# A change to a kernel

A Trainium2 kernel in raw Bass. Each change is traced through the code before it is run; then its result is given, and at the end why.

## The inputs

From the reference program:

~~~python
D_MODEL = 1024
BATCH = 1
SEQ = 512
DEPTH = 1
DEC_BATCH = 8
DEC_SEQ = 4
PAST_LEN = 4096
PAGE_SIZE = 128
HEAD_DIM = 64
NSA_HEADS = 8
NSA_KV_GROUPS = 2
NSA_REP = NSA_HEADS // NSA_KV_GROUPS
NSA_N_BRANCH = 3
CMP_BLOCK = 32
CMP_STRIDE = 16
CMP_SPAN = CMP_BLOCK // CMP_STRIDE
CMP_HIDDEN = 128
SEL_BLOCK = 64
N_SEL = 16
NSA_WINDOW = 512
BLOCKS_PER_PAGE = PAGE_SIZE // SEL_BLOCK
DIL_CONFIGS = ((128, 1), (512, 4), (2048, 16))
N_DIL_GROUPS = 3
DIL_HEADS = 8
SGU_CHUNK = 128
SGU_GROUPS = 8
SGU_WIDTH = SGU_GROUPS * HEAD_DIM
D_FF = 4 * D_MODEL
N_BRANCHES = 3
NSA_Q_W = NSA_HEADS * HEAD_DIM
NSA_KV_W = NSA_KV_GROUPS * HEAD_DIM
DIL_W = DIL_HEADS * HEAD_DIM
COL_SPLITS = (NSA_Q_W, 2 * NSA_N_BRANCH * NSA_KV_W, NSA_N_BRANCH * NSA_HEADS, 3 * N_DIL_GROUPS * DIL_W, 2 * SGU_WIDTH, N_BRANCHES * D_MODEL)
D_IN = sum(COL_SPLITS)
SPLIT_POINTS = tuple(int(c) for c in np.cumsum(COL_SPLITS)[:-1])
BLOCK_Q = 128
SEL_Q_BLOCK = 32
FORCED_SCORE = 1e4
RMS_EPS = 1e-6
~~~

The reference program's inputs, by name, type and shape:

~~~text
x_prompt: float32 [1, 512, 1024]
x_sample: float32 [8, 4, 1024]
cache_cmp_kv: float32 [320, 1, 128, 2, 2, 64]
cache_sel_kv: float32 [320, 1, 128, 2, 2, 64]
cache_win_kv: float32 [8, 1, 512, 2, 2, 64]
cache_dil1_kv: float32 [8, 1, 128, 2, 8, 64]
cache_dil2_kv: float32 [8, 1, 512, 2, 8, 64]
cache_dil3_kv: float32 [8, 1, 2048, 2, 8, 64]
page_table: int32 [8, 32]
norm_mix_g: float32 [1, 1024]
w_in: float32 [1, 1024, 10008]
cmp_pe: float32 [1, 2, 32, 64]
cmp_w1: float32 [1, 2, 2048, 128]
cmp_b1: float32 [1, 2, 128]
cmp_w2: float32 [1, 2, 128, 64]
sgu_ln_g: float32 [1, 512]
sgu_ln_b: float32 [1, 512]
sgu_w: float32 [1, 8, 128, 128]
sgu_b: float32 [1, 8, 128]
w_branch_a: float32 [1, 512, 1024]
w_branch_b: float32 [1, 512, 1024]
w_branch_c: float32 [1, 512, 1024]
w_out: float32 [1, 1024, 1024]
norm_mlp_g: float32 [1, 1024]
w_up: float32 [1, 1024, 4096]
w_down: float32 [1, 4096, 1024]
norm_final_g: float32 [1024]
~~~

## The kernel

This version passes the check below. Parts that the changes do not touch are left out, as marked.

~~~python
from contextlib import ExitStack
import numpy as np
import concourse.bass as bass
from concourse import mybir
F32 = mybir.dt.float32
I32 = mybir.dt.int32
ALU = mybir.AluOpType
ACT = mybir.ActivationFunctionType
AX = mybir.AxisListType
P = 128
D = 1024
KD = D // P
SEQ = 512
B = 8
S = 4
NS = B * S
NT = SEQ + NS
HT = NT // 2
# ... lines 19 to 22 left out
DH = 64
G = 2
R = 4
SCALE = DH ** -0.5
# ... lines 27 to 37 left out
GELU_C = 0.7978845608028654
GELU_A = 0.044715
RMS_EPS = 1e-6
LN_EPS = 1e-5
RING = 9
UNIT = KD * P
# ... lines 44 to 47 left out
C_EPS = C_ONE + P
# ... lines 49 to 67 left out
def shape_constants():
# ... lines 69 to 73 left out
    for at, d in ((C_MC, 1), (C_M4, 4), (C_M16, 16)):
# ... lines 75 to 85 left out
    at = np.arange(P)
# ... lines 87 to 108 left out
    r[:, R_SGU:R_SGU + NS] = (b[:, None] == (np.arange(NS) // S)[None, :]) & (
        s[:, None] <= (np.arange(NS) % S)[None, :])
    return c, r
U_V = 0
U_U = U_V + 4
# ... lines 114 to 120 stand in the diff
def weight_stream(w_in, w_a, w_b, w_c, w_out, w_up, w_down):
    w = np.zeros((N_UNITS, P, UNIT), np.float32)
    def cols(m, c):
        return m[:, c].reshape(-1, P, len(c)).transpose(1, 0, 2)
    def unit(u, m, c):
        w[u].reshape(P, KD, P)[:, :, :len(c)] = cols(m, c)
# ... lines 127 to 132 left out
    at = 1304 + 4608
# ... lines 134 to 136 left out
    for i in range(4):
        w[U_V + i] = v[:, 2 * i:2 * i + 2].reshape(P, UNIT)
    for p in range(4):
        for n in range(9):
            unit(U_DIL + 9 * p + n, w_in, 1304 + n * 512 + P * p + np.arange(P))
# ... lines 142 to 157 stand in the diff
        unit(U_UP + j, w_up, P * j + np.arange(P))
    for j in range(8):
        m = cols(w_down, P * j + np.arange(P))
# ... lines 161 to 184 left out
class Chain:
    def __init__(self, eng, sem):
        self.eng, self.sem, self.n, self.base, self.per = eng, sem, 0, 0, 0
    def on(self, eng):
        self.eng = eng
        return self
    def link(self, ins):
        self.n += 1
        ins.then_inc(self.sem, 1)
        self.wait()
    def count(self, ins):
        self.n += 1
        ins.then_inc(self.sem, 1)
    def wait(self):
        at = self.base + self.n
        hold(self.eng, self.sem, at)
    def enter(self, turn, per):
        self.start, self.per, self.base = self.n, per, turn * per
# ... lines 203 to 206 left out
        self.base = 0
MET = [None, 32]
def hold(eng, sem, value):
    if not isinstance(value, int):
        eng.wait_ge(*MET)
    eng.wait_ge(sem, value)
def trunk(nc, t):
    ctx = ExitStack()
    with ctx:
        def sb(name, shape, stack=ctx, dt=F32):
            return stack.enter_context(nc.sbuf_tensor(name, shape, dt))
        def sem(name):
            return ctx.enter_context(nc.semaphore(name))
        banks = [ctx.enter_context(nc.psum_tensor(f"bank{i}", [P, 512], F32)) for i in range(8)]
# ... lines 221 to 223 left out
        hT = sb("hT", [P, KD, NT])
        oaT = sb("oaT", [P, R, NT])
        obT = sb("obT", [P, 4, NT])
        ocT = sb("ocT", [P, 4, NT])
# ... lines 228 to 230 left out
        bgate = sb("bgate", [P, 2, 3])
        ident = con[:, C_ID:C_ID + P]
        ones = con[:, C_ONE:C_ONE + P]
# ... lines 234 to 240 stand in the diff
        def ring_slot(wr, u):
            return wr[:, u % RING, :]
        class Track:
            put = 0
        bulk = [("dil3", b) for b in range(B)] + [("dil2", b) for b in range(B)] \
            + [("dil1", b) for b in range(B)] + [("win", b) for b in range(B)]
        sent = {"n": 0}
        def bulk_copies(eng, n):
            for name, b in bulk[sent["n"]:sent["n"] + n]:
                src, dst = t["cache_" + name], t["new_" + name]
                w, c = src.shape[1], src.shape[2]
                n_el = (w - S) * c
                if sent["n"] and sent["n"] % 2 == 0:
                    eng.wait_ge(sm["bulk_done"], 16 * sent["n"])
# ... lines 255 to 262 left out
        def load_units(sp, wr, u0, n):
            for u in range(u0, u0 + n):
                if u >= RING:
                    sp.wait_ge(sm["w_used"], u - RING + 1)
                sp.dma_start(ring_slot(wr, u), t["w"][u]).then_inc(w_landed[u % RING], 16)
        def unit_landed(eng, u, turn=0, per=0):
# ... lines 269 to 280 left out
        xk = sb("xk", [P, KD * NT], pc)
        xT = xk[:, :].rearrange("p (k q) -> p k q", k=KD)
# ... lines 283 to 286 left out
        p1 = ExitStack()
# ... lines 288 to 339 left out
        def rms_act(act, ch, src, sqb, n, rstd, squares=True):
# ... lines 341 to 798 left out
        def att_dve(dve, ch, turn, base, widths, nsa, masks, gate=None):
# ... lines 800 to 871 left out
        s_xa = sem("chunk_joined")
# ... lines 873 to 1185 left out
        s_dr = sem("dil_tile_copied")
# ... lines 1187 to 1303 left out
        for gg in range(2):
# ... lines 1305 to 1308 left out
        for gg in range(2):
# ... lines 1310 to 1317 left out
        p4 = ExitStack()
# ... lines 1319 to 1325 left out
        imp = sb("imp", [P, NSEG + 1], p4)
        score = [sb(f"score{i}", [P, NB], p4) for i in range(2)]
        part = sb("part", [P, NB], p4)
        best = sb("best", [P, 8], p4)
# ... lines 1330 to 1335 stand in the diff
        LQ = GB * 3 * 136
        lq = [w1f[:, LQ * i:LQ * i + LQ].rearrange("p (j g c) -> p j g c", j=GB, g=3)
# ... lines 1338 to 1343 stand in the diff
        s_w = sem("window_scores_ready")
        s_wr = sem("window_scores_read")
        s_s = sem("sel_scores_ready")
        s_sr = sem("sel_scores_read")
        s_a = sem("cmp_scores_ready")
# ... lines 1349 to 1352 left out
        s_imr = sem("importance_read")
# ... lines 1354 to 1368 left out
        s_dp = sem("dil_probs_ready")
        s_dt = sem("dil_probsT_written")
        s_dc = sem("dil_probsT_read")
# ... lines 1372 to 1375 left out
        def quad_landed(eng, n):
            for who in range(2):
                got = sum(quad_shares(m)[who] for m in range(n % NQ, n + 1, NQ))
                if quad_shares(n)[who]:
                    eng.wait_ge(s_ql[n % NQ][who], 16 * got)
        def quad_read(eng, n):
            name, gg, c = QUADS[n]
            if name == "win_k":
                eng.wait_ge(s_w, gg + 1)
            elif name == "sel":
                eng.wait_ge(s_s, 8 * gg + c + 1)
            elif name == "sel_v":
                eng.wait_ge(s_e, 10 * gg + c + 1)
# ... lines 1389 to 1394 left out
        def load_quad(eng, engine, who, n):
# ... lines 1396 to 1413 left out
            if name == "win_k":
                src = t["win_k"][b].rearrange("j p n -> p j n")
            elif name == "win_v":
                src = t["win_v"][b].rearrange("j p c n -> p j (c n)")
            elif name == "dil_v":
                src = t["dil_v"][b, :, c, :].rearrange("j p n -> p j n")
            elif c == 0:
                src = t["dil_k0"][b].rearrange("j p n -> p j n")
            else:
                src = t["dil_k12"][b, (c - 1) // 2, (c - 1) % 2].rearrange("j p n -> p j n")
# ... lines 1424 to 1518 left out
        def sel_act(act, gg, c):
            act.wait_ge(s_s, 8 * gg + c + 1)
            act.activation(T[gg][:, 512 * c:512 * c + 512], banks[4 + c % 2][:, :],
                           ACT.Copy).then_inc(s_sr, 1)
# ... lines 1523 to 1543 left out
        def sel_exp_act(act, gg):
            act.wait_ge(s_sm, gg + 1)
            act.activation(T[gg][:, 0:T_NEW + S], T[gg][:, 0:T_NEW + S], ACT.Exp, scale=SCALE,
                           bias=mt[:, gg, 1:2], accum_out=dn[:, gg, 1:2])
            act.activation(T[gg][:, T_NEW + S:T_CMP], T[gg][:, T_NEW + S:T_CMP], ACT.Exp, scale=SCALE,
                           bias=mt[:, gg, 2:3], accum_out=dn[:, gg, 2:3]).then_inc(s_se, 1)
# ... lines 1550 to 1572 left out
        def dil_exp_act(act, gg):
            act.wait_ge(s_dm, gg + 1)
            act.activation(TD[gg][:, :], TD[gg][:, :], ACT.Exp, scale=SCALE, bias=md[:, gg:gg + 1],
                           accum_out=dd[:, gg:gg + 1]).then_inc(s_de, 1)
        def dil_probs_dve(dve, ch, gg):
            dve.wait_ge(s_de, gg + 1)
            ch.link(dve.reciprocal(dd[:, gg:gg + 1], dd[:, gg:gg + 1]))
            dve.tensor_scalar(TD[gg][:, :], TD[gg][:, :], dd[:, gg:gg + 1], None,
                              ALU.mult).then_inc(s_dp, 1)
# ... lines 1582 to 1587 left out
        def flip_pe(pe, gg, k):
            at = 10 * gg + k
            if k in (0, 8, 9):
                pe.wait_ge(s_sp, 3 * gg + (1, 2, 3)[(0, 8, 9).index(k)])
# ... lines 1592 to 1598 stand in the diff
                last = pe.transpose(banks[4 + at % 3][0:m, P * i:P * i + P], T[gg][:, c0:c0 + m], ident)
            last.then_inc(s_ft, 1)
        def flip_act(act, gg, k):
            at = 10 * gg + k
            act.wait_ge(s_ft, at + 1)
            if at >= 3:
                act.wait_ge(s_e, at - 2)
            bank, to = banks[4 + at % 3], pT[:, at % 3, :]
            if k < 9:
                act.activation(to, bank[:, :], ACT.Copy).then_inc(s_fc, 1)
                return
            for i, (c0, m) in enumerate(turns_of(k)):
                last = act.activation(to[0:m, P * i:P * i + P], bank[0:m, P * i:P * i + P], ACT.Copy)
            last.then_inc(s_fc, 1)
# ... lines 1613 to 1641 left out
        def spread_pe(pe, gg):
            pe.wait_ge(s_om, gg + 1)
            pe.wait_ge(s_dc, gg + 1)
            pe.matmul(banks[1][:, 0:64], om[:, :], row[:, R_SPR:R_SPR + 64], start=True,
                      stop=True).then_inc(s_os, 1)
        def spread_act(act, gg):
            act.wait_ge(s_os, gg + 1)
            act.activation(oaT[:, :, SEQ + 16 * gg:SEQ + 16 * gg + 16],
                           banks[1][:, 0:64].rearrange("p (r t) -> p r t", r=R),
                           ACT.Copy).then_inc(s_or, 1)
        def dil_flip_pe(pe, gg):
            pe.wait_ge(s_dp, gg + 1)
            pe.wait_ge(s_dsr, 2)
# ... lines 1655 to 1660 stand in the diff
                                    TD[gg][:, P * c:P * c + m], ident)
            last.then_inc(s_dt, 1)
        def dil_flip_act(act, gg):
            act.wait_ge(s_dt, gg + 1)
            if gg:
                act.wait_ge(s_dvv, 10 * gg)
            for n in range(2):
                act.activation(pTD[:, 512 * n:512 * n + 512], banks[n][:, :], ACT.Copy)
            act.activation(pTD[:, 1024:1152], banks[2][:, 0:P], ACT.Copy)
            act.activation(pTD[0:12, 1152:1280], banks[2][0:12, P:2 * P], ACT.Copy).then_inc(s_dc, 1)
        def dil_values_pe(pe, gg, c):
            if c == 0:
                pe.wait_ge(s_dc, gg + 1)
# ... lines 1674 to 1693 left out
        def dil_spread_pe(pe, gg):
            pe.wait_ge(s_dom, gg + 1)
            pe.wait_ge(s_dc, gg + 1)
# ... lines 1697 to 1699 left out
            last.then_inc(s_dos, 1)
        def dil_spread_act(act, gg):
            act.wait_ge(s_dos, gg + 1)
# ... lines 1703 to 1708 stand in the diff
            def _(sp):
                def load_new(gg):
                    for g in range(3):
# ... lines 1712 to 1726 left out
            @block.gpsimd
            def _(pool):
                for n in range(len(QUADS)):
# ... lines 1730 to 1761 stand in the diff
                ch.count(dve.memset(imp[:, :], 0.0))
                ch.link(dve.memset(qb[:, :, :], 0.0))
                for g in range(G):
# ... lines 1765 to 1801 left out
            def _(pe):
                pe.wait_ge(s_qb, 1)
                cmp_pe(pe)
# ... lines 1805 to 1813 stand in the diff
                    flip_pe(pe, gg, 0)
                    flip_pe(pe, gg, 1)
                    if gg:
                        spread_pe(pe, 0)
                        dil_spread_pe(pe, 0)
                    dil_flip_pe(pe, gg)
# ... lines 1820 to 1827 stand in the diff
        pc.close()
        FACTORS = {1: ("A11", "B11"), 2: ("A12", "B21"), 3: ("S4", "B22"), 4: ("A22", "T4"),
                   5: ("S1", "T1"), 6: ("S2", "T2"), 7: ("S3", "T3")}
        ORDER = (1, 2, 6, 7, 4, 5, 3)
        SEVEN = {2: 1, 6: 2, 7: 3, 4: 4, 5: 6, 3: 7}
        ELEVEN = {2: 2, 6: 3, 7: 4, 4: 8, 5: 10, 3: 11}
        p6 = ExitStack()
        x6 = sb("x6", [P, KD, NT], p6)
        wr7 = sb("wring7", [P, 6, UNIT], p6)
        ws = sb("wsum", [P, 2, 3, 512], p6)
        u7 = sb("u7", [P, 5, HT], p6)
        th = sb("th", [P, 3, 4 * HT], p6)
        acc = sb("acc", [P, NT], p6)
        sqt = sb("sqt", [P, 2, NT], p6)
# ... lines 1842 to 1877 stand in the diff
            if units == 2:
# ... lines 1879 to 1900 stand in the diff
             "T4": cols_of(tm[:, 2, :], 4)}
        def input_sum(dve, b, n):
            out, x, y = {"T1": ("T1", "T3", "B11"), "T2": ("T2", "B22", "T1"),
                         "T3": ("T3", "B22", "T3"), "T4": ("T4", "B21", "T2")}[n]
            return dve.tensor_tensor(b[out], b[x], b[y], ALU.subtract)
        def weight_sum(dve, w, n):
            out, x, y, op = (("S1", "S3", "A22", ALU.add), ("S2", "S1", "A11", ALU.subtract),
                             ("S3", "A11", "S3", ALU.subtract), ("S4", "A12", "S2", ALU.subtract))[n]
            return dve.tensor_tensor(w[out], w[x], w[y], op)
        def product(pe, bank, w, b, k_tiles, first, last):
            for k in range(k_tiles):
                mm = pe.matmul(bank, w[:, P * k:P * k + P], b[:, k, :], start=first and k == 0,
                               stop=last and k == k_tiles - 1)
            return mm
        def made6(eng, at, n):
            if n == 3:
                eng.wait_ge(s_bu, at + 1)
            else:
                eng.wait_ge(s_bm, 6 * at + ORDER.index(n) + 1)
        def sum_of_squares_pe(pe, hf, bank, added, ready, done):
            c = slice(HT * hf, HT * hf + HT)
            pe.wait_ge(*added)
            pe.wait_ge(*ready)
            for m, q in enumerate((acc[:, c], sqt[:, 0, c], sqt[:, 1, c])):
                mm = pe.matmul(bank, ones, q, start=m == 0, stop=m == 2)
            mm.then_inc(done, 1)
        def residual_dve(dve, x, p, p1, scale, s_done, base, made, kept, s_last):
            u2, u3 = u7[:, 0, :], u7[:, 1, :]
            def add(out, a):
                if scale == 1.0:
                    ins = dve.tensor_tensor(out, a, out, ALU.add)
                else:
                    ins = dve.scalar_tensor_tensor(out=out, in0=a, scalar=scale, in1=out,
                                                   op0=ALU.mult, op1=ALU.add)
                ins.then_inc(s_done, 1)
            def read(n):
                dve.wait_ge(s_done, base + n)
# ... lines 1938 to 1949 left out
            dve.tensor_tensor(u2, p[6], p1, ALU.add).then_inc(s_done, 1)
            made(7)
            read(3)
            dve.tensor_tensor(u3, p[7], u2, ALU.add).then_inc(s_done, 1)
# ... lines 1954 to 1977 left out
        def squares_act(act, jp, st):
            for k in (2 * jp, 2 * jp + 1):
                if k >= 3:
                    act.wait_ge(s_xa, 5 * st + k - 2)
                act.activation(acc[:, :] if k == 0 else sqt[:, k % 2, :], x6[:, k, :],
                               ACT.Square).then_inc(s_xs, 1)
        def squares_dve(dve, jp, st):
            for k in (2 * jp, 2 * jp + 1):
                dve.wait_ge(s_xs, 6 * st + k + 1)
                if k:
                    if k > 1:
                        dve.wait_ge(s_xa, 5 * st + k - 1)
                    dve.tensor_tensor(acc[:, :], acc[:, :], sqt[:, k % 2, :], ALU.add
                                      ).then_inc(s_xa, 1)
        def tiles_of_x(jp):
            return [[x6[:, 2 * jp + a, HT * b:HT * b + HT] for b in range(2)] for a in range(2)]
# ... lines 1994 to 2158 stand in the diff
        s_rd = sem("up_product_read")
        s_at = sem("activation_tile_ready")
        flat_h = hT[:, :, :].rearrange("p k q -> p (k q)")
# ... lines 2162 to 2169 left out
        TB = {}
        for g in range(4):
            for name in ("B11", "T3", "B21", "B22"):
                TB[g, name] = cols_of(homes.pop(0), 4)
        for g in range(3):
            for name in ("T1", "T2", "T4"):
# ... lines 2176 to 2182 stand in the diff
            return {"A11": a11, "A12": a12, "S3": a21, "A22": a22, "S1": s[:, 0, :], "S2": s[:, 1, :],
                    "S4": s[:, 2, :]}
        def pair_landed(eng, v):
            for x in range(U7 + 2 * v, U7 + 2 * v + 2):
# ... lines 2187 to 2202 left out
        with nc.Block() as block:
            @block.sync
            def _(sp):
# ... lines 2206 to 2209 left out
                for hf in range(2):
                    for m in range(2 if hf == 0 else 4):
                        n = 4 if hf == 0 else 2
                        sp.wait_ge(sm["h_ready"], 3 * KD + KD * hf + n * m + n)
# ... lines 2214 to 2217 left out
            def _(act):
                def root(n, hf, bank):
                    act.wait_ge(sm["ss_ready"], 2 * n + hf)
                    act.activation(rstd[:, HT * hf:HT * hf + HT], bank[:, 0:HT], ACT.Sqrt,
                                   scale=1.0 / D, bias=con[:, C_EPS:C_EPS + 1]
# ... lines 2223 to 2225 left out
                for n, at in enumerate(FIRST):
                    act.wait_ge(s_pr, n + 1) if n < 3 else act.wait_ge(s_u7, 1)
                    act.activation(u7[:, at, :], first_bank(at), ACT.Relu).then_inc(s_ar, 1)
# ... lines 2229 to 2244 left out
            def _(dve):
# ... lines 2246 to 2268 left out
                def tile_sums(i):
                    b = {n: TB[i // 4, n][:, i % 4, :]
                         for n in ("B11", "T3", "B21", "B22", "T1", "T2", "T4")}
                    for n in ("T1", "T2", "T3", "T4"):
                        ins = input_sum(dve, b, n)
# ... lines 2274 to 2339 left out
                for jp in range(4):
# ... lines 2341 to 2347 left out
                    def made(n):
                        if n == 3:
                            dve.wait_ge(s_u7, 16 + 4 * jp + 4)
                        else:
                            dve.wait_ge(s_dp, DP + 6 * jp + ORDER.index(n) + 1)
# ... lines 2353 to 2358 left out
            def _(pe):
                pair_landed(pe, 0)
                for hf in range(2):
                    for k in range(KD):
                        pe.wait_ge(sm["h_ready"], KD + KD * hf + k + 1)
                        for u in range(2):
                            mm = pe.matmul(first_bank(2 * u + hf), wr7[:, (U7 + u) % 6, P * k:P * k + P],
# ... lines 2366 to 2369 left out
                for i in range(1, 16):
                    w = weight_tiles(i)
                    pair_landed(pe, i)
                    for o, n in enumerate(ORDER):
# ... lines 2374 to 2382 left out
                        if n in (6, 7, 3):
                            pe.wait_ge(s_wt, WT + 4 * (i - 1) + {6: 2, 7: 3, 3: 4}[n])
# ... lines 2385 to 2389 left out
                for jp in range(4):
                    for g in range(4):
# ... lines 2392 to 2394 left out
                        for o, n in enumerate(ORDER):
                            if g == 0:
                                if o == 1:
                                    pe.wait_ge(s_ar, kept(15 + jp))
                                elif o == 0 and jp < 2:
                                    pe.wait_ge(s_rd, up_read(14 + jp, 7))
                                elif o == 0:
                                    pe.wait_ge(s_dr, DR + 11 * (jp - 2) + 11)
                                elif jp == 0:
                                    pe.wait_ge(s_rd, up_read(15, SEVEN[ORDER[o - 1]]))
                                else:
                                    pe.wait_ge(s_dr, DR + 11 * (jp - 1) + ELEVEN[ORDER[o - 1]])
                            if jp == 0 and o == 0:
                                pe.wait_ge(s_at, at_sums(4 * g + 3))
                            if n in (6, 7, 3):
                                pe.wait_ge(s_wt, WT + 4 * (v - 1) + {6: 2, 7: 3, 3: 4}[n])
                            a, b = FACTORS[n]
                            mm = product(pe, prod_bank7(16 + jp, n), w[a], TB[g, b], 4, g == 0,
                                         g == 3)
                            if o == 6:
                                mm.then_inc(s_u7, 1)
                            elif g == 3:
                                mm.then_inc(s_dp, 1)
                            if v == 31 and n in (5, 3):
                                hf = 0 if n == 5 else 1
# ... lines 2420 to 2426 left out
                sp.wait_ge(sm["out_done"], 48 + 16 * 6)
                sp.wait_ge(sm["store_done"], 256)
                sp.wait_ge(sm["bulk_done"], 16 * sent["n"])
# ... lines 2430 to 2436 stand in the diff
       ("w1", (P, 2, 16, HID)), ("w2", (HID, 2, DH)), ("pe_t", (P, 2, 16)), ("b1", (HID, 2)),
       ("page_table", (1, B * PAGES)), ("cmp_pages", (320, P, 256)), ("sel_pages", (320, P, 256)),
       ("win_k", (B, P, 512)), ("win_v", (B, P, 4, P)), ("dil_k0", (B, P, 512)),
       ("dil_k12", (B, 4, 2, P, 512)), ("dil_v", (B, P, 9, 512)),
# ... lines 2441 to 2443 left out
def kernel(x_prompt, x_sample, cache_cmp_kv, cache_sel_kv, cache_win_kv, cache_dil1_kv,
# ... lines 2445 to 2452 left out
    a = {
# ... lines 2454 to 2462 left out
        "bs": np.concatenate([f(sgu_b)[0], np.tile(f(sgu_b)[0, :, :S], (1, B))], 1
# ... lines 2464 to 2479 left out
    for name, shape in _IN:
# ... lines 2481 to 2483 left out
        t[name] = nc.dram_tensor(f"in_{name}", shape, mybir.dt.from_np(v.dtype),
                                 kind="ExternalInput").ap()
# ... lines 2486 to 2508 left out
~~~

## The check

Each version is built for the chip and then run in the instruction-level simulator with its race detector on. The run must end, and the outputs must be finite and agree with the reference within bounds. A version can fail by a data race, a semaphore race, a deadlock, NaN or inf, wrong values, a read of memory that it has not written, or a refusal by the build. The simulator fills memory that was never written with NaN and refuses most reads of bytes that still belong to an earlier tile.

## Change 1, to the kernel above

~~~diff
--- before.py
+++ after.py
@@ -114,7 +114,8 @@
 U_A = U_U + 4
 U_DIL = U_A + 11
 U_MIX = U_DIL + 36
-U_OUT = U_MIX + 36
+U_BR = U_MIX + 24
+U_OUT = U_BR + 12
 U_UP = U_OUT + 8
 U_DN = U_UP + 32
 N_UNITS = U_DN + 32
@@ -142,16 +143,11 @@
     at = 1304 + 4608 + 1024
     rows = np.concatenate([g * 256 + r * DH + d for r in range(R) for g in range(G)])
     br = [w_a[rows], w_b, w_c]
-    u = U_MIX
-    for f in range(13):
-        if f < 12:
-            for h in range(2):
-                unit(u + h, w_in, at + f % 3 * D + P * (2 * (f // 3) + h) + np.arange(P))
-            u += 2
-        if f:
-            w[u] = np.concatenate([cols(br[(f - 1) % 3], P * (2 * ((f - 1) // 3) + h) + np.arange(P))
-                                   for h in range(2)], 1).reshape(P, UNIT)
-            u += 1
+    for f in range(12):
+        two = [P * (2 * (f // 3) + h) + np.arange(P) for h in range(2)]
+        for h in range(2):
+            unit(U_MIX + 2 * f + h, w_in, at + f % 3 * D + two[h])
+        w[U_BR + f] = np.concatenate([cols(br[f % 3], c) for c in two], 1).reshape(P, UNIT)
     for j in range(8):
         w[U_OUT + j] = cols(w_out, P * j + np.arange(P))[:, [0, 2, 4, 6, 1, 3, 5, 7]].reshape(P, UNIT)
     for j in range(32):
@@ -234,7 +230,7 @@
         names = ("const_landed g_landed sq_ready ss_ready std_ready h_ready w_used "
                  "dve_chain act_chain bulk_done out_done store_done".split())
         sm = {n: sem(n) for n in names}
-        x_landed = [sem(f"x_landed{k}") for k in range(KD)]
+        x_landed = [sem(f"input_landed{k}") for k in range(KD)]
         w_landed = [sem(f"w_landed{i}") for i in range(RING)]
         MET[0] = sm["const_landed"]
         dve_chain = Chain(None, sm["dve_chain"])
@@ -1330,6 +1326,7 @@
         mt = sb("mt", [P, 2, 3], p4)
         dn = sb("dn", [P, 2, 3], p4)
         md = sb("md", [P, 2], p4)
+        gst = sb("gst", [P, 2, NT], p4)
         dd = sb("dd", [P, 2], p4)
         om = sb("om", [P, P], p4)
         w1f = w1[:, :, :, :].rearrange("p k j h -> p (k j h)")
@@ -1338,6 +1335,11 @@
               for i in range(2)]
         omD = w1f[:, 2 * LQ:2 * LQ + 512]
         dvn = con[0:3 * S, C_HEAD:C_HEAD + GB * 512].rearrange("p (j n) -> p j n", j=GB)
+        gw = [xk[:, UNIT * i:UNIT * i + UNIT] for i in range(2)]
+        s_gw = [x_landed[4], x_landed[5]]
+        s_gh = sem("gate_half_ready")
+        s_gr = sem("gate_half_read")
+        s_gs = [x_landed[6], x_landed[7]]
         s_ql = [[sem(f"quad_landed{i}"), sem(f"quad_landed_pool{i}")] for i in range(NQ)]
         s_vn = sem("new_values_landed")
         s_qb = sem("queries_ready")
@@ -1592,7 +1594,7 @@
             if at >= 3:
                 pe.wait_ge(s_fc, at - 2)
             elif at == 2:
-                pe.wait_ge(s_imr, 2)
+                pe.wait_ge(s_gr, GATES_K)
             else:
                 pe.wait_ge(s_sr, 16)
             for i, (c0, m) in enumerate(turns_of(k)):
@@ -1655,6 +1657,7 @@
             if gg:
                 pe.wait_ge(s_or, gg)
                 pe.wait_ge(s_dor, gg)
+                pe.wait_ge(s_gr, BEFORE_V[9])
             for c in range(10):
                 m = P if c < 9 else 12
                 last = pe.transpose(banks[c // 4][0:m, P * (c % 4):P * (c % 4) + P],
@@ -1703,6 +1706,52 @@
             act.activation(obT[:, :, SEQ + 16 * gg:SEQ + 16 * gg + 16],
                            banks[2][:, 0:64].rearrange("p (k t) -> p k t", k=4),
                            ACT.Copy).then_inc(s_dor, 1)
+        GATES_K, GATES_V = 24, 24
+        BEFORE_K = [GATES_K * i // 17 for i in range(18)]
+        BEFORE_V = [GATES_K + GATES_V * i // 18 for i in range(19)]
+        def gate_halves(gg, c, keys):
+            if keys:
+                at = c - 1 if gg == 0 else 8 + c
+                n = list(range(BEFORE_K[at], BEFORE_K[at + 1])) if at >= 0 else []
+            else:
+                n = list(range(BEFORE_V[9 * gg + c], BEFORE_V[9 * gg + c + 1])) if c < 9 else []
+            return n[:-1], n[-1:]
+        def gate_bank(h):
+            return banks[6 if h < GATES_K else 0][:, 0:HT]
+        def gate_load(act, u):
+            if u < 2:
+                act.wait_ge(s_a, 1)
+            else:
+                act.wait_ge(s_gh, 2 * u - 2)
+            act.dma_start(gw[u % 2], t["w"][U_MIX + u]).then_inc(s_gw[u % 2], 16)
+        def gate_pe(pe, halves):
+            for h in halves:
+                u, hf = h // 2, h % 2
+                if hf == 0:
+                    pe.wait_ge(s_gw[u % 2], 16 + 16 * (u // 2 + 1))
+                if h == 0:
+                    pe.wait_ge(s_imr, 2)
+                elif h == GATES_K:
+                    pe.wait_ge(s_dc, 1)
+                else:
+                    pe.wait_ge(s_gr, h)
+                for k in range(KD):
+                    mm = pe.matmul(gate_bank(h), gw[u % 2][:, P * k:P * k + P],
+                                   hT[:, k, HT * hf:HT * hf + HT], start=(k == 0), stop=(k == KD - 1))
+                mm.then_inc(s_gh, 1)
+        def gate_act(act, halves):
+            for h in halves:
+                u, hf = h // 2, h % 2
+                if hf == 0 and u >= 2:
+                    act.wait_ge(s_gs[u % 2], 16 + 16 * (u // 2))
+                act.wait_ge(s_gh, h + 1)
+                act.activation(gst[:, u % 2, HT * hf:HT * hf + HT], gate_bank(h), ACT.Tanh, scale=0.5
+                               ).then_inc(s_gr, 1)
+                if hf:
+                    if u + 2 < 24:
+                        gate_load(act, u + 2)
+                    act.wait_ge(s_gr, h + 1)
+                    act.dma_start(t["scr_gates"][u], gst[:, u % 2, :]).then_inc(s_gs[u % 2], 16)
         with nc.Block() as block:
             SECOND = QAT["sel_v", 1, 0]
             @block.sync
@@ -1730,32 +1779,38 @@
                     load_quad(pool, mybir.EngineType.Pool, 1, n)
             @block.scalar
             def _(act):
+                gate_load(act, 0)
+                gate_load(act, 1)
                 cmp_exp_act(act)
-                for c in range(8):
-                    sel_act(act, 0, c)
-                sel_exp_act(act, 0)
-                sel_act(act, 1, 0)
-                dil_exp_act(act, 0)
-                for c in range(1, 8):
-                    sel_act(act, 1, c)
-                for k in range(2):
-                    flip_act(act, 0, k)
-                dil_flip_act(act, 0)
-                for k in range(2, 10):
-                    flip_act(act, 0, k)
-                    if k == 3:
-                        sel_exp_act(act, 1)
-                    if k == 4:
-                        dil_exp_act(act, 1)
-                for k in range(2):
-                    flip_act(act, 1, k)
-                spread_act(act, 0)
-                dil_spread_act(act, 0)
-                dil_flip_act(act, 1)
-                for k in range(2, 10):
-                    flip_act(act, 1, k)
+                for gg in range(2):
+                    for c in range(9):
+                        mid, end = gate_halves(gg, c, True)
+                        gate_act(act, mid)
+                        if c < 8:
+                            sel_act(act, gg, c)
+                        gate_act(act, end)
+                        if gg and c == 4:
+                            sel_exp_act(act, 0)
+                            dil_exp_act(act, 0)
+                for gg in range(2):
+                    for k in range(2):
+                        flip_act(act, gg, k)
+                    if gg:
+                        spread_act(act, 0)
+                        dil_spread_act(act, 0)
+                    dil_flip_act(act, gg)
+                    for c in range(10):
+                        if c < 8:
+                            flip_act(act, gg, c + 2)
+                        mid, end = gate_halves(gg, c, False)
+                        gate_act(act, mid + end)
+                        if gg == 0 and c == 4:
+                            sel_exp_act(act, 1)
+                            dil_exp_act(act, 1)
                 spread_act(act, 1)
                 dil_spread_act(act, 1)
+                for i in range(2):
+                    act.wait_ge(s_gs[i], 16 + 16 * 12)
             @block.vector
             def _(dve):
                 ch = dve_chain.on(dve)
@@ -1805,9 +1860,12 @@
                 for gg in range(2):
                     window_pe(pe, gg)
                     for c in range(9):
+                        mid, end = gate_halves(gg, c, True)
                         dil_step_pe(pe, gg, c)
+                        gate_pe(pe, mid)
                         if c < 8:
                             sel_pe(pe, gg, c)
+                        gate_pe(pe, end)
                         if gg == 0 and c == 0:
                             importance_pe(pe)
                 for gg in range(2):
@@ -1820,8 +1878,10 @@
                     for c in range(10):
                         if c < 8:
                             flip_pe(pe, gg, c + 2)
+                        mid, end = gate_halves(gg, c, False)
                         values_pe(pe, gg, c)
                         dil_values_pe(pe, gg, c)
+                        gate_pe(pe, mid + end)
                 spread_pe(pe, 1)
                 dil_spread_pe(pe, 1)
         p4.close()
@@ -1842,36 +1902,26 @@
         pA = ExitStack()
         mT = sb("mT", [P, KD, NT], pA)
         tm = sb("tm", [P, 3, 4 * HT], pA)
-        tb = sb("tb", [P, 3, 3, 2 * HT], pA)
-        gm = sb("gm", [P, 2, 4, HT], pA)
+        GM = 4
+        gm = sb("gm", [P, GM, 2, NT], pA)
         s_x6 = sem("x_again_landed")
         s_bu = sem("merge_pair_used")
         s_bm = sem("merge_product_ready")
         s_bk = sem("merge_first_product_kept")
         s_bs = sem("merge_product_read")
         s_wm = sem("merge_weight_sums_ready")
-        s_tm = sem("merge_input_sums_ready")
-        s_gt = sem("merge_gates_ready")
+        s_gl = [x_landed[i] for i in range(GM)]
+        s_bt = sem("branch_tile_ready")
+        s_br = sem("branch_tile_read")
         s_mt = sem("merged_ready")
         s_xs = sem("x_square_ready")
         s_xa = sem("x_square_added")
         s_xl6 = sem("last_square_ready")
-        SEQ6 = []
-        for f in range(13):
-            SEQ6 += [("g", f)] if f < 12 else []
-            SEQ6 += [("b", f - 1)] if f else []
-        SEQ6 += [("o", f) for f in range(4)]
-        UNIT6 = [0]
-        for kind, f in SEQ6:
-            UNIT6 += [UNIT6[-1] + (1 if kind == "b" else 2)]
-        BASE6 = [0]
-        for kind, f in SEQ6:
-            BASE6 += [BASE6[-1] + (11 if kind == "o" else 7)]
         def stream_landed(eng, x):
             s = x % 6
-            eng.wait_ge(w_landed[s], 16 * (-(-(U_MIX - s) // RING) + x // 6 + 1))
+            eng.wait_ge(w_landed[s], 16 * (-(-U_MIX // RING) - (s >= 1) + x // 6 + 1))
         def load_stream(sp, x):
-            sp.dma_start(wr7[:, x % 6, :], t["w"][U_MIX + x]).then_inc(w_landed[x % 6], 16)
+            sp.dma_start(wr7[:, x % 6, :], t["w"][U_BR + x]).then_inc(w_landed[x % 6], 16)
         def prod_bank(at, n):
             return banks[(ORDER.index(n) - at) % 8][:, 0:HT]
         def parts(x, units, m):
@@ -1879,22 +1929,15 @@
                 a, b = wr7[:, x % 6, :], wr7[:, (x + 1) % 6, :]
                 return a[:, 0:512], a[:, 512:1024], b[:, 0:512], b[:, 512:1024]
             return tuple(wr7[:, x % 6, 256 * i:256 * i + 256] for i in range(4))
-        def weights6(at):
-            kind, f = SEQ6[at]
-            a11, a12, a21, a22 = parts(UNIT6[at], 1 if kind == "b" else 2, at)
-            n = 256 if kind == "b" else 512
-            s = [ws[:, at % 2, i, 0:n] for i in range(3)]
+        def weights6(f):
+            a11, a12, a21, a22 = parts(12 + 2 * f, 2, f)
+            s = [ws[:, f % 2, i, :] for i in range(3)]
             return {"A11": a11, "A12": a12, "S3": a21, "A22": a22, "S1": s[0], "S2": s[1], "S4": s[2]}
         def cols_of(ap, k):
             return ap.rearrange("p (k q) -> p k q", k=k)
         H = {"B11": hT[:, 0:4, 0:HT], "T3": hT[:, 0:4, HT:NT], "B21": hT[:, 4:8, 0:HT],
              "B22": hT[:, 4:8, HT:NT], "T1": cols_of(th[:, 0, :], 4), "T2": cols_of(th[:, 1, :], 4),
              "T4": cols_of(th[:, 2, :], 4)}
-        BR = []
-        for i, src in enumerate((oaT, obT, ocT)):
-            BR += [{"B11": src[:, 0:2, 0:HT], "T3": src[:, 0:2, HT:NT], "B21": src[:, 2:4, 0:HT],
-                    "B22": src[:, 2:4, HT:NT], "T1": cols_of(tb[:, i, 0, :], 2),
-                    "T2": cols_of(tb[:, i, 1, :], 2), "T4": cols_of(tb[:, i, 2, :], 2)}]
         mP = mT[:, :, :].rearrange("p (j two) q -> p j two q", two=2)
         M = {"B11": mP[:, :, 0, 0:HT], "T3": mP[:, :, 0, HT:NT], "B21": mP[:, :, 1, 0:HT],
              "B22": mP[:, :, 1, HT:NT], "T1": cols_of(tm[:, 0, :], 4), "T2": cols_of(tm[:, 1, :], 4),
@@ -1994,165 +2037,137 @@
         with nc.Block() as block:
             @block.sync
             def _(sp):
-                for x in range(6):
+                def load_gates(f):
+                    for h in range(2):
+                        sp.dma_start(gm[:, f % GM, h, :], t["scr_gates"][2 * f + h]
+                                     ).then_inc(s_gl[f % GM], 16)
+                for x in range(3):
                     load_stream(sp, x)
-                for k in range(KD):
-                    sp.dma_start(x6[:, k, :], t["xT"][:, k, :]).then_inc(s_x6, 16)
-                for x in range(6, 50):
-                    sp.wait_ge(s_bu, max(at for at in range(28) if UNIT6[at] <= x - 6) + 1)
+                for f in range(2):
+                    load_gates(f)
+                for x in range(3, 6):
                     load_stream(sp, x)
+                for f in range(2, GM):
+                    load_gates(f)
+                for x in range(6, 26):
+                    sp.wait_ge(s_bu, x - 5 if x < 18 else 12 + (x - 18) // 2 + 1)
+                    load_stream(sp, x)
+                    if x < 14:
+                        sp.wait_ge(s_br, 4 * (x - 5))
+                        load_gates(x - 2)
+                    if x < 14 and x >= 6 + 0:
+                        sp.dma_start(x6[:, x - 6, :], t["xT"][:, x - 6, :]).then_inc(s_x6, 16)
             @block.scalar
             def _(act):
-                for at, (kind, f) in enumerate(SEQ6):
-                    made6(act, at, 1)
-                    if at:
-                        act.wait_ge(s_bs, BASE6[at - 1] + (3 if SEQ6[at - 1][0] == "o" else 2))
-                    act.activation(u7[:, 4, :], prod_bank(at, 1), ACT.Copy).then_inc(s_bk, 1)
-                    if kind == "g":
-                        for q, n in ((0, 1), (2, 4), (3, 5), (1, 7)):
-                            act.wait_ge(s_bs, BASE6[at] + n)
-                            g = gm[:, f % 2, q, :]
-                            act.activation(g, g, ACT.Tanh, scale=0.5).then_inc(s_gt, 1)
-                    elif kind == "o" and f < 3:
-                        act.wait_ge(s_bs, BASE6[at] + 11)
+                for f in range(4):
+                    act.wait_ge(s_bm, 6 * f + 1)
+                    if f:
+                        act.wait_ge(s_bs, 11 * (f - 1) + 3)
+                    act.activation(u7[:, 4, :], prod_bank(f, 1), ACT.Copy).then_inc(s_bk, 1)
+                    if f < 3:
+                        act.wait_ge(s_bs, 11 * f + 11)
                         squares_act(act, f, 0)
             @block.vector
             def _(dve):
                 ch = dve_chain.on(dve)
-                def weight_sum6(at, n):
-                    if at >= 24 + 4:
-                        return
-                    w = weights6(at)
+                def weight_sum6(f, n):
                     if n == 0:
-                        for x in range(UNIT6[at], UNIT6[at + 1]):
+                        for x in range(12 + 2 * f, 14 + 2 * f):
                             stream_landed(dve, x)
-                        if at >= 2:
-                            dve.wait_ge(s_bu, at - 1)
+                        if f >= 2:
+                            dve.wait_ge(s_bu, 12 + f - 1)
                     elif n in (1, 3):
-                        dve.wait_ge(s_wm, 4 * at + (n + 1) // 2)
-                    weight_sum(dve, w, n).then_inc(s_wm, 1)
-                def input_sums(b, at, names=("T1", "T2", "T3", "T4")):
-                    for n in names:
-                        if n in ("T2", "T4"):
-                            dve.wait_ge(s_tm, at + {"T2": 1, "T4": 2}[n])
-                        input_sum(dve, b, n).then_inc(s_tm, 1)
-                input_sums(H, 0, ("T1", "T2"))
-                weight_sum6(0, 0)
-                weight_sum6(0, 1)
-                input_sums(H, 0, ("T3",))
-                weight_sum6(0, 2)
-                input_sums(H, 0, ("T4",))
-                weight_sum6(0, 3)
-                for at, (kind, f) in enumerate(SEQ6):
-                    base = BASE6[at]
-                    p = {n: prod_bank(at, n) for n in ORDER}
-                    u2, u3, c1, c2, p1 = (u7[:, n, :] for n in range(5))
-                    if kind == "o":
-                        for n in range(4):
-                            weight_sum6(at + 1, n)
-                        if f == 0:
-                            dve.wait_ge(s_x6, 16 * KD)
-                        else:
-                            squares_dve(dve, f - 1, 0)
-                        residual_dve(dve, tiles_of_x(f), p, p1, 0.5, s_bs, base,
-                                     lambda n: made6(dve, at, n), (s_bk, at + 1),
-                                     s_xl6 if f == 3 else None)
-                        continue
+                        dve.wait_ge(s_wm, 4 * f + (n + 1) // 2)
+                    weight_sum(dve, weights6(f), n).then_inc(s_wm, 1)
+                for f in range(12):
                     jp, i = f // 3, f % 3
-                    m = [[mT[:, 2 * jp + a, HT * b:HT * b + HT] for b in range(2)] for a in range(2)]
-                    g = [gm[:, f % 2, q, :] for q in range(4)]
-                    def to(q, c):
-                        return g[q] if kind == "g" else c
-                    def gated(q, c, n):
-                        if kind == "g":
-                            return
-                        dve.wait_ge(s_gt, 4 * f + {0: 1, 2: 2, 3: 3, 1: 4}[q])
-                        dve.wait_ge(s_bs, base + n)
-                        out = m[q // 2][q % 2]
-                        ins = dve.scalar_tensor_tensor(out=out if i == 0 else c, in0=g[q], scalar=1.0,
-                                                       in1=c, op0=ALU.add, op1=ALU.mult)
-                        if i == 0:
-                            ch.count(ins)
-                            return
-                        ch.link(ins)
-                        ins = dve.tensor_tensor(out, out, c, ALU.add)
-                        if i == 2:
-                            ins.then_inc(s_mt, 1)
-                        else:
-                            ch.count(ins)
-                    dve.wait_ge(s_bk, at + 1)
-                    made6(dve, at, 2)
-                    dve.tensor_tensor(to(0, c1), p[2], p1, ALU.add).then_inc(s_bs, 1)
-                    weight_sum6(at + 1, 0)
-                    gated(0, c1, 1)
-                    made6(dve, at, 6)
-                    dve.tensor_tensor(u2, p[6], p1, ALU.add).then_inc(s_bs, 1)
-                    weight_sum6(at + 1, 1)
-                    made6(dve, at, 7)
-                    dve.wait_ge(s_bs, base + 2)
-                    dve.tensor_tensor(u3, p[7], u2, ALU.add).then_inc(s_bs, 1)
-                    weight_sum6(at + 1, 2)
-                    made6(dve, at, 4)
-                    dve.wait_ge(s_bs, base + 3)
-                    dve.tensor_tensor(to(2, c2), p[4], u3, ALU.add).then_inc(s_bs, 1)
-                    weight_sum6(at + 1, 3)
-                    gated(2, c2, 4)
-                    made6(dve, at, 5)
-                    dve.tensor_tensor(to(3, c1), p[5], u3, ALU.add).then_inc(s_bs, 1)
-                    dve.tensor_tensor(u2, p[5], u2, ALU.add).then_inc(s_bs, 1)
-                    gated(3, c1, 5)
-                    made6(dve, at, 3)
-                    dve.wait_ge(s_bs, base + 6)
-                    dve.tensor_tensor(to(1, c2), p[3], u2, ALU.add).then_inc(s_bs, 1)
-                    gated(1, c2, 7)
-                    if at < 2:
-                        for n in range(2 * at, min(2 * at + 2, 3)):
-                            input_sums(BR[n], 4 + 4 * n)
-                    if kind == "b" and i == 2:
+                    dve.wait_ge(s_gl[f % GM], 16 + 32 * (f // GM + 1))
+                    for q, (h, b) in enumerate(((0, 0), (1, 0), (0, 1), (1, 1))):
+                        dve.wait_ge(s_bt, 3 * f + q + 1) if q < 3 else dve.wait_ge(s_bu, f + 1)
+                        c = slice(HT * b, HT * b + HT)
+                        g, m = gm[:, f % GM, h, c], mT[:, 2 * jp + h, c]
+                        dve.scalar_tensor_tensor(
+                            out=m if i == 0 else g, in0=g, scalar=1.0,
+                            in1=banks[4 * (f % 2) + q][:, 0:HT], op0=ALU.add,
+                            op1=ALU.mult).then_inc(s_br, 1)
+                        if i:
+                            dve.wait_ge(s_br, 4 * f + q + 1)
+                            ins = dve.tensor_tensor(m, m, g, ALU.add)
+                            if i == 2:
+                                ins.then_inc(s_mt, 1)
+                            else:
+                                ch.count(ins)
+                    if i == 1:
+                        ch.wait()
+                    if i == 2:
                         b = {n: M[n][:, jp, :] for n in M}
-                        for n, name in enumerate(("T1", "T2", "T3", "T4")):
+                        for name in ("T1", "T2", "T3", "T4"):
                             if name != "T3":
                                 dve.wait_ge(s_mt, 8 * jp + {"T1": 4, "T2": 5, "T4": 6}[name])
                             input_sum(dve, b, name).then_inc(s_mt, 1)
+                    if f == 10:
+                        for n in range(4):
+                            weight_sum6(0, n)
+                for f in range(4):
+                    if f < 3:
+                        for n in range(4):
+                            weight_sum6(f + 1, n)
+                    if f == 0:
+                        dve.wait_ge(s_x6, 16 * KD)
+                    else:
+                        squares_dve(dve, f - 1, 0)
+                    def made(n):
+                        if n == 3:
+                            dve.wait_ge(s_bu, 12 + f + 1)
+                        else:
+                            dve.wait_ge(s_bm, 6 * f + ORDER.index(n) + 1)
+                    residual_dve(dve, tiles_of_x(f), {n: prod_bank(f, n) for n in ORDER}, u7[:, 4, :],
+                                 0.5, s_bs, 11 * f, made, (s_bk, f + 1), s_xl6 if f == 3 else None)
             @block.tensor
             def _(pe):
-                for at, (kind, f) in enumerate(SEQ6):
-                    w = weights6(at)
-                    for x in range(UNIT6[at], UNIT6[at + 1]):
+                for f in range(12):
+                    stream_landed(pe, f)
+                    src = (oaT, obT, ocT)[f % 3]
+                    for q, (h, b) in enumerate(((0, 0), (1, 0), (0, 1), (1, 1))):
+                        if f >= 2:
+                            pe.wait_ge(s_br, 4 * (f - 2) + q + 1)
+                        for k in range(4):
+                            mm = pe.matmul(banks[4 * (f % 2) + q][:, 0:HT],
+                                           wr7[:, f % 6, 512 * h + P * k:512 * h + P * k + P],
+                                           src[:, k, HT * b:HT * b + HT], start=(k == 0), stop=(k == 3))
+                        mm.then_inc(s_bt if q < 3 else s_bu, 1)
+                for f in range(4):
+                    w = weights6(f)
+                    for x in range(12 + 2 * f, 14 + 2 * f):
                         stream_landed(pe, x)
                     for o, n in enumerate(ORDER):
-                        if o == 0 and at > 1:
-                            pe.wait_ge(s_bs, BASE6[at - 1])
-                        elif o == 1 and at:
-                            pe.wait_ge(s_bk, at)
-                        elif o > 1 and at:
-                            last = ELEVEN if SEQ6[at - 1][0] == "o" else SEVEN
-                            pe.wait_ge(s_bs, BASE6[at - 1] + last[ORDER[o - 1]])
+                        if f == 0:
+                            if n in (1, 2, 6, 7, 4):
+                                pe.wait_ge(s_mt, 24 + {1: 1, 2: 2, 6: 6, 7: 7, 4: 8}[n])
+                        elif o == 0 and f > 1:
+                            pe.wait_ge(s_bs, 11 * (f - 1))
+                        elif o == 1:
+                            pe.wait_ge(s_bk, f)
+                        elif o > 1:
+                            pe.wait_ge(s_bs, 11 * (f - 1) + ELEVEN[ORDER[o - 1]])
                         if n in (6, 7, 3):
-                            pe.wait_ge(s_wm, 4 * at + {6: 2, 7: 3, 3: 4}[n])
-                        if at == 0 and n in (6, 7, 4):
-                            pe.wait_ge(s_tm, {6: 2, 7: 3, 4: 4}[n])
-                        elif kind == "b" and f < 3 and n == 6:
-                            pe.wait_ge(s_tm, 4 + 4 * f + 4)
-                        elif kind == "o" and f == 0 and n in (1, 2, 6, 7, 4):
-                            pe.wait_ge(s_mt, 24 + {1: 1, 2: 2, 6: 6, 7: 7, 4: 8}[n])
+                            pe.wait_ge(s_wm, 4 * f + {6: 2, 7: 3, 3: 4}[n])
                         a, b = FACTORS[n]
-                        rhs = H if kind == "g" else BR[f % 3] if kind == "b" else M
-                        product(pe, prod_bank(at, n), w[a], rhs[b], 2 if kind == "b" else 4, True, True
+                        product(pe, prod_bank(f, n), w[a], M[b], 4, True, True
                                 ).then_inc(s_bu if n == 3 else s_bm, 1)
-                        if at == 27 and n in (5, 3):
+                        if f == 3 and n in (5, 3):
                             hf = 0 if n == 5 else 1
-                            sum_of_squares_pe(pe, hf, banks[5 if hf else 4][:, 0:HT], (s_xa, 5),
+                            sum_of_squares_pe(pe, hf, banks[4 + hf][:, 0:HT], (s_xa, 5),
                                               (s_xl6, hf + 1), sm["ss_ready"])
         pA.close()
         p7 = ExitStack()
         QT = 4 * HT
         a7 = sb("aT", [P, 14, QT], p7)
         rstd = th[:, 0, 0:NT]
-        s_dp, DP = s_bm, 6 * 28
-        s_dr, DR = s_bs, BASE6[28]
-        s_wt, WT = s_wm, 4 * 28
-        s_ar, AR = s_bk, 28
+        s_dp, DP = s_bm, 24
+        s_dr, DR = s_bs, 44
+        s_wt, WT = s_wm, 16
+        s_ar, AR = s_bk, 4
         s_u7 = sem("ffn_pair_used")
         s_th = sem("hidden_sums_ready")
         s_pr = sem("up_product_ready")
@@ -2176,7 +2191,7 @@
                 TB[g, name] = cols_of(homes.pop(0), 4)
         for name in ("T1", "T2", "T4"):
             TB[3, name] = cols_of(late.pop(0), 4)
-        U7 = U_UP - U_MIX
+        U7 = U_UP - U_BR
         def weight_tiles(v):
             a11, a12, a21, a22 = parts(U7 + 2 * v, 2, v)
             s = ws[:, v % 2, :, :]
@@ -2430,7 +2445,7 @@
 _OUTS = [("yT", (P, KD, NT)), ("kvT", (P, 6, SEQ)), ("kvS", (P, 6, NS)), ("dilT", (4, P, 6, SEQ)),
          ("new_win", (B, 512, 256)), ("new_dil1", (B, 128, 1024)), ("new_dil2", (B, 512, 1024)),
          ("new_dil3", (B, 2048, 1024)), ("sgu_v", (NS, 512))]
-_SCRATCH = [("scr_gate", (B, G, S, R, 3)), ("scr_v", (NS, 2, P))]
+_SCRATCH = [("scr_gates", (24, P, NT)), ("scr_gate", (B, G, S, R, 3)), ("scr_v", (NS, 2, P))]
 _IN = [("xT", (P, KD, NT)), ("con", (P, C_END)), ("row", (P, R_END)), ("norm_g", (P, 3, KD)),
        ("w", (N_UNITS, P, UNIT)), ("ln_g", (1, 512)), ("ln_b", (1, 512)), ("wsT", (P, 8, P)),
        ("ws4", (NS, 8, NS)), ("bs", (2, 4, P + NS)), ("half", (2, P)),
~~~

### Trace

1. Hunks in order.
 - Unit map: U_MIX holds 24 gate units, U_BR = U_MIX+24 holds 12 branch units, and U_OUT keeps its value. The packing in `weight_stream` follows.
 - x_landed is renamed.
 - p4 gains gst [P,2,NT], the gw views of xk, s_gh, s_gr, and reuse of x_landed[4..7].
 - `flip_pe` at==2 waits s_gr; `dil_flip_pe(1)` waits s_gr.
 - New gate_halves, gate_bank (banks 6 and 0), gate_load, gate_pe and gate_act.
 - The scalar and tensor programs of block 4 are interleaved anew.
 - Phase 6: gm becomes [P,4,2,NT], tb goes, s_tm and s_gt go, s_bt and s_br arrive, s_gl = x_landed[0..3]. Branches become plain matmuls, and all three compute programs and the sync one are rewritten.
 - Phase 7 bases and U7 change; DRAM scr_gates (24,P,NT) is new.

2. Unit numbers. U_A=8, U_DIL=19, U_MIX=55, U_BR=79, U_OUT=91. `w[U_BR + f]` concatenates two (P,4,128) blocks, so half h, k-tile k sits at 512h+128k, which is how the PE slices it. U7 = U_UP−U_BR = 20, and 20%6 = 2, the same slot as the old 44%6. The loop to x=25 leaves units 20..25 loaded, as 44..49 were before.

3. Does `stream_landed` count right? Units 0..54 over 9 slots give slot 0 seven loads and slots 1 to 5 six each. `-(-U_MIX // RING) - (s >= 1)` gives 7 and 6. It agrees.

4. Gate loads. u=0,1 wait s_a≥1. For u=2 the wait is s_gh≥2, both halves of unit 0; for u=23 it is 44, the halves of unit 21. The PE waits 16+16(u//2+1): 32 for u=0 and 208 for u=23, given one earlier 16 on each x_landed semaphore. That first 16, and what cmp_pe reads in xk, are in left-out lines.

5. gst. `act.wait_ge(s_gs[u % 2], 16 + 16 * (u // 2))` for u=2 is 32, the first store landed. The store itself is issued after `act.wait_ge(s_gr, h + 1)`. Twelve stores per slot are awaited before the block ends, so scr_gates is complete for phase 6.

6. Schedule of halves. BEFORE_K runs 0,1,2,4,5,7,...,22,24 over 17 places, starting at gg=0,c=1; the PE has issued importance_pe before that. BEFORE_V runs 24 to 48, with entry 9 = 36. PE and Activation issue mid, sel, end in the same order. Each half waits for the read of the previous half, which Activation can reach.

7. Banks. Half 0 waits s_imr 2 on bank 6; flip at==2 waits s_gr 24, the read of half 23. Half 24 waits s_dc 1 on bank 0, and dil_flip_pe(1) waits s_gr 36. Does half 36 overwrite bank 0 before pTD is copied for gg=1? `dil_values_pe` at c==0 waits s_dc gg+1 = 2 earlier in the PE stream, so that closes.

8. Moving sel_exp_act(0) to gg=1,c=4 could block if DVE, held on s_se, owed the PE a read. The DVE program's order there is left out, so this stays open.

9. Phase 6 PE. f=0 fills banks 0..3, f=1 banks 4..7, and f=2 waits s_br q+1. At f=11 q=3, s_bu becomes 12. The first Winograd product writes bank 0 after s_mt 25, later than DVE's reads for f=10. Product 4 in bank 4 waits s_mt 32, after all f=11 reads. For pair 1 the first bank is 7, already free. The B21 order matches q=1: s_mt 26.

10. Phase 6 weight ring. x=6 waits s_bu 1, x=12 waits 7, x=18 and 19 wait 13, x=25 waits 16. Each is the last user of unit x−6.

11. gm reload. Does the wait cover every reader of the slot? SP executes `sp.wait_ge(s_br, 4 * (x - 5))` then `load_gates(x - 2)`. At x=6 it waits 4 and loads gates 4 into slot 0. For f=0, i=0, the only reader of g is the instruction that increments s_br, because its output goes to m. That trip is safe.

12. Now x=7: SP waits s_br≥8 and loads gates 5 into slot 5%4 = 1. For f=1, i=1, DVE runs `scalar_tensor_tensor(out=... g, ...).then_inc(s_br, 1)`. For q=3 this brings s_br to 8. After `dve.wait_ge(s_br, 4 * f + q + 1)` (also 8) it issues `dve.tensor_tensor(m, m, g, ALU.add)`, which reads gm[:,1,1,272:544]. Its completion goes to dve_chain, which SP never waits on here.

13. Could another wait order it? SP's earlier `s_bu` wait at x=7 is 2, raised by the PE when f=1's matmuls finish, before DVE's read. The s_gl wait of f=5 is on the consuming side only. So the second DMA of load_gates(5), h=1, writes the bytes that the add still reads. Both are released by the same value 8. The same holds at x=8 for f=2 and at x=10 for f=4.

14. Weighing. The gm write by DMA against the DVE add is unordered on every schedule; timing may leave the values right, but the race detector sees the missing edge. The xk use and the DVE order in block 4 are possible faults in unseen lines and rank below. The forecast is a data race on gm, first at slot 1.

Verdict before the run: it fails with a data race (chance of passing: 7 in 100).

### Result

The version failed with a data race.

~~~text
RaceCondition: Single-core race (core 0)
WRITE(gm) without proper synchronization with prior op READ(gm) which is DVE instruction #1103, but this WRITE is only synchronized with DVE instructions through #1102. The current op is SDMA packets on HWDGE queue of SP (qSPDynamicHW) engines 0,1,2,3,4,5,6,7,8,9,10,11,12,13,14,15 (#711 on engine 0).
Prior Instruction I-14039 : DVE TensorTensor wait:S[branch_tile_read]>=8 out=[dt.float32@mT_set+816:[[4352, 128], [1, 272]]] in=[dt.float32@mT_set+816:[[4352, 128], [1, 272]], dt.float32@gm_set+1904:[[4352, 128], [1, 272]]] op=AluOpType.add  update:S[dve_chain]++1
Current Instruction I-13925 :  SP DMACopy out=[dt.float32@gm_set+1632:[[4352, 128], [1, 544]]] in=[dt.float32@scr_gates_set+765952:[[544, 128], [1, 544]]] queue=qSPDynamicHW mode=Copy oob_is_err=True cce_op=AluOpType.bypass single_packet=False ant_dge_precooked=True  update:S[input_landed1]+=16
~~~

## Trying a fix

Step 12 found it: DVE add #1103 reads at `gm_set+1904`, while SP's write at `gm_set+1632`, fed by gate unit 11, is ordered only through #1102. SP must wait past the add; the next multiply's `s_br` increment does that for every slot.

~~~diff
--- before.py
+++ after.py
@@ -2054,5 +2054,5 @@
                     load_stream(sp, x)
                     if x < 14:
-                        sp.wait_ge(s_br, 4 * (x - 5))
+                        sp.wait_ge(s_br, 4 * (x - 5) + 1)
                         load_gates(x - 2)
                     if x < 14 and x >= 6 + 0:
~~~

The extra count comes from the first multiply of f = x-5, which the Vector engine issues after the last add of f = x-6. That covers both kinds of add. No cycle arises: gates x-5 were requested at x-3 or in the prologue, and branch unit x-5 is already requested. At x=13 the wait is 33, from f=8. The remaining risk is a fault that this race hid in phase 6 or in the left-out lines of phase 7. Chance of passing: 85 in 100.

The patched version passed the check.

The run confirms that the race is gone and that none followed it; the patched version was not run on a chip. The patch cures the fault: the next multiply is issued after `ch.wait()` or after the T1 sum's `s_mt` wait, which cover the adds. f=0, f=3 and f=6 have no add, yet the reloads of their slots wait for the next multiply too. The printed code shows no second place to mend.

## Why change 1 failed

A slot may be reloaded only after its last reader, and an in-place product's completion is not that where an add still reads the product, as for i=1 and i=2. Before the change no DMA wrote `gm`: the Vector engine filled it and the Activation engine took the tanh in place.

Harm on a chip is not shown. HWDGE's first byte takes about 0.6 µs, and the formula on the Trainium skill's VectorE page, measured at 512 and 2048 elements, gives about 0.44 µs for the 272-element add, so the read may finish first; no wait makes it do so.

The trace in hindsight. Steps 12 and 13 decided it, and they hold. Steps 4 and 8 left doubts on left-out lines (the first 16 and cmp_pe's reads in xk; DVE order around `sel_exp_act`). The patched version keeps those lines and passed the check, so neither fails it there; that settles nothing about a chip.

To carry over. When a semaphore serves as the "slot free" signal for whatever rewrites the slot, check that the rewrite is ordered after every instruction that reads the slot, later readers of an in-place result included, and do so separately for each branch such as i=0 and i>0.
